# A change to a kernel

A Trainium2 kernel in Tile. Each change is traced through the code before it is run; then its result is given, and at the end why.

## The inputs

From the reference program:

~~~python
D_MODEL = 1024
BATCH = 1
SEQ = 256
DEPTH = 2
GRID_W = 64
CTX_LEN = 256
EPS = 1e-6
ROPE_THETA = 10000.0
Q_BLOCK = 128
FOURIER_WIDTH = D_MODEL // 4
FOURIER_GROUPS = 4
FOURIER_GROUP_DIM = FOURIER_WIDTH // FOURIER_GROUPS
DIFF_WIDTH = D_MODEL - FOURIER_WIDTH
DIFF_HEAD_DIM = 64
DIFF_V_DIM = 2 * DIFF_HEAD_DIM
DIFF_HEADS = DIFF_WIDTH // DIFF_V_DIM
IN_WIDTH_EVEN = 3 * DIFF_WIDTH + FOURIER_WIDTH
ATTN_SCALE = DIFF_HEAD_DIM ** -0.5
LAMBDA_STD = 0.1
CONV_WIDTH = 31
D_FF = -(-8 * D_MODEL // (3 * 256)) * 256
N_A_LAYERS = DEPTH // 2
N_B_LAYERS = DEPTH - N_A_LAYERS
D_RNN = D_MODEL
RG_HEADS = 4
RG_BLOCK = D_RNN // RG_HEADS
CONV_W = 4
RG_C = 8.0
HEAD_DIM = 128
N_HEADS = D_MODEL // HEAD_DIM
D_ATT = N_HEADS * HEAD_DIM
MOBA_BLOCK = 256
MOBA_TOPK = 3
Q_CHUNK = 16
NEG_INF = -1e30
_drawn_inputs = setup_inputs
def setup_inputs(seed=0):
    out = dict(first_inputs(seed))
    for name, value in second_inputs(seed + 1).items():
        if name != "x":
            out[name + "_2"] = value
    return out
def setup_inputs(seed=0):
    import zlib
    import numpy as np
    out = dict(_drawn_inputs(seed))
    spreads = {}
    factors = {'ev_lambda_q2': 8.0,
     'od_pw1_b': 8.0,
     'od_dw_b': 6.042,
     'od_ln_g': 3.55,
     'od_ln_b': 7.726,
     'od_pw2_b': 5.187,
     'norm_g_2': 5.685,
     'rg_conv_b_2': 7.574,
     'rg_b_a_2': 8.0,
     'rg_b_x_2': 8.0,
     'kv_norm_g_2': 8.0,
     'kv_mod_b_2': 8.0,
     'final_norm_g_2': 2.795}
    for name, (base, spread) in spreads.items():
        noise = np.random.default_rng([zlib.crc32(name.encode()), seed]).standard_normal(out[name].shape)
        drawn = base * np.exp(spread * noise) if base else spread * noise
        out[name] = jnp.asarray(drawn.astype(out[name].dtype))
    for name, factor in factors.items():
        out[name] = (out[name] * factor).astype(out[name].dtype)
    return out
~~~

## The kernel

This version passes the check below. Parts that the changes do not touch are left out, as marked.

~~~python
import math
from contextlib import ExitStack, contextmanager
import numpy as np
import concourse.bacc as bacc
import concourse.bass as bass
import concourse.tile as tile
from concourse import mybir
from concourse.bass_utils import run_bass_kernel_spmd
F32 = mybir.dt.float32
F32R = mybir.dt.float32r
AF = mybir.ActivationFunctionType
OP = mybir.AluOpType
AX = mybir.AxisListType
D = 1024
KT = 8
S = 256
FF = 2816
NF = FF // 256
EPS = 1e-6
HD = 6
TAPS = 31
HALO = TAPS // 2
NEG = -1e30
COLS = {}
def _layout():
    off = 0
    for name, n in [
        ("c", 8), ("c_ctx", 8), ("c_2", 8), ("mod_b", 160),
        ("mix_g0", 8), ("mix_g1", 8), ("ffn_g0", 8), ("ffn_g1", 8), ("norm_g20", 8), ("norm_g21", 8),
        ("subln_g", 1), ("lam", 4), ("pw1_b", 16), ("dw_b", 8), ("ln_g", 8), ("ln_b", 8), ("pw2_b", 8),
        ("final_g", 8), ("rg_conv_w", 32), ("rg_conv_b", 8), ("rg_b_a", 8), ("rg_b_x", 8),
        ("rg_lambda", 8), ("kv_norm_g", 8), ("final_norm_g_2", 8), ("dw_w", 256),
    ]:
        COLS[name] = (off, n)
        off += n
    return off
NCOLS = _layout()
def _constants():
# ... lines 39 to 51 left out
    quad = np.tile(np.eye(32, dtype=np.float32), (4, 1))
    ca = np.concatenate([ident, ones, sel, mask, quad], axis=1)
    t = np.arange(S, dtype=np.float64)
    ang = 2.0 * np.pi * (np.outer(t, t) % S) / S
    ct = np.cos(ang).astype(np.float32).reshape(2, 128, S).transpose(1, 0, 2).reshape(128, 2 * S)
    st = np.sin(ang).astype(np.float32).reshape(2, 128, S).transpose(1, 0, 2).reshape(128, 2 * S)
    c = np.arange(64, dtype=np.float64)
    angc = 2.0 * np.pi * (np.outer(c, c) % 64) / 64
    cc = np.zeros((128, 128), np.float32)
    sc = np.zeros((128, 128), np.float32)
    for b in range(2):
        cc[64 * b:64 * b + 64, 64 * b:64 * b + 64] = np.cos(angc) / 128.0
        sc[64 * b:64 * b + 64, 64 * b:64 * b + 64] = -np.sin(angc) / 128.0
    inv = (np.float32(10000.0) ** (-np.arange(0, 32, 2, dtype=np.float32) / np.float32(32))).astype(np.float32)
    row = np.repeat(np.arange(S // 64, dtype=np.float32), 64)
    col = np.tile(np.arange(64, dtype=np.float32), S // 64)
    a32 = np.concatenate([row[:, None] * inv, col[:, None] * inv], axis=-1).astype(np.float32)
    cos = np.tile(np.cos(a32).T, (4, 1)).astype(np.float32)
    sin = np.tile(np.sin(a32).T, (4, 1)).astype(np.float32)
    one_col = np.zeros((128, 64), np.float32)
    one_col[:, 32] = 1.0
    cb = np.concatenate([perm, cos, sin, ct, st, cc, sc, one_col], axis=1)
    return np.ascontiguousarray(ca), np.ascontiguousarray(cb)
CB_OFF = {"perm": (0, 128), "cos": (128, 256), "sin": (384, 256), "ct": (640, 512), "st": (1152, 512),
          "cc": (1664, 128), "sc": (1792, 128), "one_col": (1920, 64)}
NCB = 1984
SEG = {n: i for i, n in enumerate((
    "a0.sh1", "a0.sc1", "a0.g1", "a0.sh2", "a0.sc2", "a0.g2", "a1.sh1", "a1.sc1", "a1.g1", "a1.sh2", "a1.sc2",
    "a1.g2", "m0.sh", "m0.sc", "m0.g", "m1.sh", "m1.sc", "m1.g", "kv.sh", "kv.sc"))}
MV_ORDER = [("pe", "a0.sc1"), ("pe", "a0.sh1"), ("dve", "a0.g1"), ("dve", "a0.sh2"), ("dve", "a0.sc2"),
            ("pe", "a1.sh2"), ("dve", "a0.g2"), ("dve", "a1.sh1"), ("dve", "a1.sc1"), ("dve", "a1.g1"),
            ("pe", "a1.sc2"), ("dve", "m0.sh"), ("pe", "a1.g2"), ("pe", "m0.sc"),
            ("dve", "kv.sh"), ("dve", "kv.sc"), ("dve", "m1.sh"), ("dve", "m1.sc"), ("pe", "m0.g"), ("pe", "m1.g")]
class Weights:
    RAW = 3
    def __init__(self, rawp, hlp, load, split):
        self.rawp, self.load_, self.split_ = rawp, load, split
        self.slots = [("h", hlp)] * 5
        self.chunks, self.raws, self.halves, self.held = [], {}, {}, []
        self.loaded = self.done = self.used = 0
    def add(self, kind, src):
        self.chunks.append((kind, src))
    def load(self, n=1):
        while n and self.loaded < min(len(self.chunks), self.done // 2 + self.RAW):
            raw = self.rawp.tile([128, 2048], F32, name="raw", tag="raw")
            self.load_(raw, self.chunks[self.loaded][1])
            self.raws[self.loaded] = raw
            self.loaded += 1
            n -= 1
    def ahead(self, n=9):
        while n and self.slots and self.done < 2 * self.loaded:
            c, j = divmod(self.done, 2)
            kind = self.chunks[c][0]
            raw = self.raws[c]
            a = 8 if kind != "rows" else 4
            if kind == "cols":
                v = raw.rearrange("p (k m) -> p k m", k=8)[:, :, 128 * j:128 * j + 128]
            else:
                v = raw[:, 1024 * j:1024 * j + 1024].rearrange("p (k m) -> p k m", k=a)
            slot = self.slots.pop(0)
            hi, lo = [slot[1].tile([128, a, 1024 // a], F32R, name=slot[0] + t, tag=slot[0] + t) for t in ("hi", "lo")]
            self.split_(v, hi, lo)
            self.halves[self.done] = (hi, lo, slot)
            self.done += 1
            n -= 1
            if j:
                del self.raws[c]
            self.load(self.RAW)
    def get(self, n=1):
        self.slots += self.held
        self.load(self.RAW)
        self.ahead()
        out = [self.halves.pop(self.used + i) for i in range(n)]
        self.held = [x[2] for x in out]
        self.used += n
        return [x[:2] for x in out]
def body(ctx, tc, A):
    nc = tc.nc
    V, ACT, G, SP, PE = nc.vector, nc.scalar, nc.gpsimd, nc.sync, nc.tensor
    ET = mybir.EngineType
    ctx.enter_context(tc.manual_schedule(engines={ET.PE, ET.SP}))
    consts = ctx.enter_context(tc.tile_pool(name="consts", bufs=1))
    rawp = ctx.enter_context(tc.tile_pool(name="rawp", bufs=3))
    hlp = ctx.enter_context(tc.tile_pool(name="hlp", bufs=5))
    mvp = ctx.enter_context(tc.tile_pool(name="mvp", bufs=3))
    wk = ctx.enter_context(tc.tile_pool(name="wk", bufs=2))
    psm = ctx.enter_context(tc.tile_pool(name="psm", bufs=3, space=bass.MemoryType.PSUM))
    psa = ctx.enter_context(tc.tile_pool(name="psa", bufs=4, space=bass.MemoryType.PSUM))
    psv = ctx.enter_context(tc.tile_pool(name="psv", bufs=1, space=bass.MemoryType.PSUM))
    cols = consts.tile([128, NCOLS], F32, name="cols")
    SP.dma_start(cols, A["cols"])
    ca = consts.tile([128, 424], F32, name="ca")
    G.dma_start(ca, A["ca"])
    xT = consts.tile([128, KT, S], F32, name="xT")
    SP.dma_start(xT, A["xT"])
    def col(name, i=0, n=1):
        o = COLS[name][0] + i
        return cols[:, o:o + n]
    def cview(name):
        o, n = COLS[name]
        return cols[:, o:o + n]
    ident = ca[:, 0:128]
    ones = ca[:, 128:256]
    sel = ca[:, 256:264]
    mask = ca[:, 264:392]
    quad = ca[:, 392:424]
    eps = consts.tile([128, 1], F32, name="eps")
    V.memset(eps, EPS)
    onesd = consts.tile([128, 128], F32, name="onesd")
    V.memset(onesd, 1.0 / D)
    def mm_tile():
        return psm.tile([128, 512], F32, name="mm", tag="mm")
    def acc_tile():
        return psa.tile([128, 512], F32, name="acc", tag="acc")
    def tmp(name="t", w=256, pool=None, bufs=2):
        return (pool or wk).tile([128, w], F32, name=name, tag=f"{name}{w}", bufs=bufs)
    sc = consts.tile([128, 24], F32, name="sc")
    ACT.activation(sc, cols[:, 0:24], AF.Silu)
    st0 = consts.tile([128, KT, 32], F32, name="st0")
    V.tensor_copy(st0[:, :, 0:16], sc[:, 0:8, None].to_broadcast([128, 8, 16]))
    V.tensor_copy(st0[:, :, 16:32], sc[:, 8:16, None].to_broadcast([128, 8, 16]))
    mods = consts.tile([128, len(SEG), 8], F32, name="mods")
    modc = consts.tile([128, 2, 8], F32, name="modc")
    class mv:
        chunks = [(kind, SEG[s], q) for kind, s in MV_ORDER for q in range(4)]
        loaded = used = op = 0
        free = [("mvp", mvp)] * 3
        tiles = {}
        acc = None
        accp = None
        todo = []
        lag = 0
        ready = set()
    def mv_load(n=9):
        while n and mv.free and mv.loaded < len(mv.chunks):
            kind, s, q = mv.chunks[mv.loaded]
            if kind == "dve" and mv.loaded >= mv.used + 2:
                return
            name, pool = mv.free.pop(0)
            w = pool.tile([128, 2, 1024], F32, name=name, tag=name)
            for kk in range(2) if s < 2 and q == 3 else ():
                SP.dma_start(w[:, kk], A["mvw"][s, q, :, kk])
            if s >= 2 or q < 3:
                SP.dma_start(w, A["mvw"][s, q])
            mv.tiles[mv.loaded] = (w, (name, pool))
            mv.loaded += 1
            n -= 1
    def mv_next(kind):
        k, s, q = mv.chunks[mv.used]
        assert k == kind, (k, kind, s)
        if mv.used not in mv.tiles:
            mv_load(1)
        return mv.tiles[mv.used][0], s, q
    def mv_done():
        mv.free.append(mv.tiles.pop(mv.used)[1])
        mv.used += 1
        mv_load()
    def mv_finish(s, ps):
        row = wk.tile([128, 256], F32, name="mvrow", tag="mvrow", bufs=1)
        def out():
            pc = mm_tile()
            for j in range(2):
                PE.matmul(pc[:, 8 * j:8 * j + 8], row[:, 128 * j:128 * j + 128], sel, start=True, stop=True)
            v = pc[:, 0:16].rearrange("p (j g) -> p g j", j=2)
            mb = cview("mod_b").rearrange("p (s g j) -> p s g j", s=len(SEG), g=4)[:, s]
            V.tensor_tensor(out=mods[:, s].rearrange("p (g j) -> p g j", g=4), in0=v[:, 0:4], in1=mb, op=OP.add)
            if s < 2:
                V.tensor_tensor(out=modc[:, s].rearrange("p (g j) -> p g j", g=4), in0=v[:, 4:8], in1=mb, op=OP.add)
            mv.ready.add(s)
        with later():
            ACT.activation(row, ps, AF.Copy)
        mv.todo.insert(0, out)
    def tick():
        if mv.todo:
            mv.todo.pop(0)()
    def flush():
        while mv.todo:
            tick()
    def mod(name):
        if SEG[name] not in mv.ready:
            flush()
        assert SEG[name] in mv.ready, name
        return mods[:, SEG[name]]
    def pump(n):
        for _ in range(n):
            w, s, q = mv_next("pe")
            if q == 0:
                flush()
                mv.ps = psv.tile([128, 256], F32, name="mvps", tag="mvps")
            o = 0 if s < 12 else 16
            for kk in range(2):
                k = 2 * q + kk
                st = st0[:, k] if s < 2 else sc[:, o + k:o + k + 1].to_broadcast([128, 32])
                for g in range(4):
                    PE.matmul(mv.ps[32 * g:32 * g + 32], st, w[:, kk, 256 * g:256 * g + 256],
                              start=(k == 0), stop=(k == KT - 1), skip_group_check=True, tile_position=(0, 32 * g))
            mv_done()
            if q == 3:
                ps = mv.ps
                mv.todo.append(lambda: mv_finish(s, ps))
    def dve_tick(n):
        for _ in range(n):
            if mv.used >= len(mv.chunks) or mv.chunks[mv.used][0] != "dve":
                return
            w, s, q = mv_next("dve")
            kk, half = divmod(mv.op, 2)
            k = 2 * q + kk
            o = 0 if s < 12 else 16
            c = sc[:, o + k:o + k + 1]
            cs = slice(512 * half, 512 * half + 512)
            if k == 0 and half == 0:
                flush()
                mv.acc = mv.accp()
            with later():
                if k == 0:
                    V.tensor_scalar(mv.acc[:, cs], w[:, kk, cs], c, None, op0=OP.mult)
                else:
                    V.scalar_tensor_tensor(out=mv.acc[:, cs], in0=w[:, kk, cs], scalar=c, in1=mv.acc[:, cs],
                                           op0=OP.mult, op1=OP.add)
            mv.op = (mv.op + 1) % 4
            if mv.op == 0:
                mv_done()
                if q == 3:
                    def sums(acc=mv.acc, s=s):
                        ps = psv.tile([128, 256], F32, name="mvps", tag="mvps")
                        for g in range(4):
                            PE.matmul(ps[32 * g:32 * g + 32], ones[:, 0:32], acc[:, 256 * g:256 * g + 256],
                                      start=True, stop=True, skip_group_check=True, tile_position=(0, 32 * g))
                        mv_finish(s, ps)
                    mv.todo += [lambda: None] * mv.lag + [sums]
    crit = []
    @contextmanager
    def later():
        with ExitStack() as st:
            for i in crit:
                st.enter_context(tc.issue_after(i))
            yield
    def gain(name, scale, g):
        t = consts.tile([128, KT], F32, name=name)
        V.scalar_tensor_tensor(out=t, in0=scale, scalar=1.0, in1=g, op0=OP.add, op1=OP.mult)
        return t
    def load(raw, src):
        SP.dma_start(raw.rearrange("p (a b) -> p a b", a=src.shape[1]), src if len(src.shape) == 3 else
                     src.rearrange("p a b -> p (a b)"))
    def split(raw, hi, lo):
        with later():
            ACT.activation(hi, raw, AF.Copy)
            V.tensor_tensor(out=lo, in0=raw, in1=hi, op=OP.subtract)
    W = Weights(rawp, hlp, load, split)
    for c in (3, 4, 5, 0, 1, 2):
# ... lines 302 to 306 left out
    def add_ffn(l):
        for f in range(NF + 1):
            if f < NF:
                W.add("cols", A[f"w13_{l}"][2 * f])
                W.add("cols", A[f"w13_{l}"][2 * f + 1])
            if f:
                W.add("down", A[f"w2_{l}"][f - 1])
# ... lines 314 to 335 left out
    def mm3k(ps, whl, xhl, k, kx, first, last, xs=None):
        hi, lo = whl
        xh, xl = xhl[:2]
        rh = xh[:, kx] if xs is None else xh[:, kx, xs]
        rl = xl[:, kx] if xs is None else xl[:, kx, xs]
        PE.matmul(ps, hi[:, k], rh, start=first, stop=False, skip_group_check=True)
        PE.matmul(ps, hi[:, k], rl, start=False, stop=False, skip_group_check=True)
        PE.matmul(ps, lo[:, k], rh, start=False, stop=last, skip_group_check=True)
    def mm3(pss, whls, xhl, ks=range(KT), xs=None, bank=1, before=None):
        n = len(ks)
        for i, k in enumerate(ks):
            if before:
                before(k)
            for b, (ps, whl) in enumerate(zip(pss, whls)):
                mm3k(ps, whl, xhl, k, k, i == 0 and b % bank == 0, i == n - 1, xs)
    def hilo(hi, lo, t, bias=None):
        if bias is None:
            a = ACT.activation(hi, t, AF.Copy)
            b = V.tensor_tensor(out=lo, in0=t, in1=hi, op=OP.subtract)
        else:
            a = ACT.activation(hi, t, AF.Identity, bias=bias)
            b = V.scalar_tensor_tensor(out=lo, in0=t, scalar=bias, in1=hi, op0=OP.add, op1=OP.subtract)
        return [a.ins, b.ins]
    def project(nblocks, hl, evac, first=2, hook=None, ks=range(KT), before=None, n=0):
# ... lines 360 to 371 left out
    class Sums:
        def __init__(self, n=1, dve=0, weights=None, to=None):
            self.ps = mm_tile()
            self.n, self.pend, self.count, self.at, self.dve, self.acc = n, [], 0, 0, dve, None
            self.w, self.to = weights, to
        def add(self, *ts):
            if self.count < self.dve:
                if self.acc is None:
                    self.acc = ts
                else:
                    to = self.acc if self.to is None else self.to
                    for o, a, t in zip(to, self.acc, ts):
                        V.tensor_tensor(out=o, in0=a, in1=t, op=OP.add)
                    self.acc = to
                if self.count == self.dve - 1:
                    self.pend.append(self.acc)
            else:
                self.pend.append(ts)
            self.count += 1
        def square(self, x):
            sq = tmp("sa", bufs=2) if self.count == 0 and self.dve else tmp("sq", bufs=4)
            ACT.activation(sq, x, AF.Square)
            self.add(sq)
        def pe(self):
            last = KT - max(self.dve - 1, 0) - 1
            for ts in self.pend:
                for i, t in enumerate(ts):
                    for j in range(2):
                        o = self.ps[:, 2 * i + j:2 * i + j + 1] if self.w is None else self.ps[:, j:j + 3:2]
                        r = onesd[:, 0:1] if self.w is None else self.w[:, self.at]
                        PE.matmul(o, t[:, 128 * j:128 * j + 128], r,
                                  start=(self.at == 0 and i + j == 0), stop=(self.at == last), skip_group_check=True)
                self.at += 1
            self.pend = []
    def spread(v, room=acc_tile):
        n = v.shape[1]
        dg = wk.tile([128, 4, 128], F32, name="dg", tag="dg", bufs=1)[:, 0:n]
        for j in range(n):
            V.tensor_scalar(dg[:, j], ident, v[:, j:j + 1], None, op0=OP.mult)
        ps = room()[:, 0:128 * n]
        PE.matmul(ps, ones, dg.rearrange("p a b -> p (a b)"), start=True, stop=True)
        return ps
    def small(n=2):
        return wk.tile([128, n], F32, name="sm", tag=f"sm{n}", bufs=4)
    dum = consts.tile([128, 1], F32, name="dum")
    def preload(func):
        ACT.activation(dum, eps, func)
    def inverse(sums):
        r = small()
        ACT.activation(r, sums.ps[:, 0:2], AF.Sqrt, bias=eps)
        V.reciprocal(r, r)
        return r
    def rstd(sums, fillers=0):
        sums.pe()
        pump(fillers)
        return spread(inverse(sums))
    hn = []
    def htile():
        pool = hn[0]
        hn.reverse()
        hh = pool.tile([128, KT, S + 2], F32R, name="hhi", tag="hhi")
        hl = pool.tile([128, KT, S + 2], F32R, name="hlo", tag="hlo")
        return hh[:, :, 0:S], hl[:, :, 0:S], hh, hl
    def modulated(x, rb, gn, sh, hl, ks=range(KT)):
        hi, lo = hl[:2]
        for k in ks:
            t = tmp("ht")
            V.scalar_tensor_tensor(out=t, in0=x[:, k], scalar=gn[:, k:k + 1], in1=rb, op0=OP.mult, op1=OP.mult)
            last = hilo(hi[:, k], lo[:, k], t, bias=sh[:, k:k + 1])
        return last
    class Raw:
        def __init__(self, g, sh, hl=None):
            self.g, self.sh = g, sh
            self.hl = hl or htile()[2:]
            hi, lo = self.hl
            v = sh[:, :, None].to_broadcast([128, KT, 2])
            ACT.activation(hi[:, :, S:], v, AF.Copy)
            V.tensor_tensor(out=lo[:, :, S:], in0=v, in1=hi[:, :, S:], op=OP.subtract)
        def add(self, n):
            hi, lo = self.hl
            g = self.g[:, n:n + 1]
            ACT.activation(hi[:, n, 0:S], xT[:, n], AF.Identity, scale=g)
            V.scalar_tensor_tensor(out=lo[:, n, 0:S], in0=xT[:, n], scalar=g, in1=hi[:, n, 0:S],
                                   op0=OP.mult, op1=OP.subtract)
        def products(self, sums, chain=inverse):
            ws = W.get(4)
            crit.clear()
            pss = [acc_tile()[:, 0:S + 2] for _ in range(4)]
            def before(k):
                if k == 2:
                    sums.pe()
                    self.r = chain(sums)
                if k == 4:
                    self.rb = spread(self.r, mm_tile)
            mm3(pss, ws, self.hl, before=before)
            return pss
        def normed(self):
            h = htile()
            crit[:] = modulated(xT, self.rb, self.g, self.sh, h)
            self.rs = tmp("sa", bufs=2)
            with later():
                ACT.activation(self.rs, self.rb, AF.Copy)
            return h
        def settle(self, ps):
            t, b = tmp("sq", bufs=4), small(1)
            V.tensor_copy(b, ps[:, S:S + 1])
            V.tensor_tensor(out=t, in0=ps[:, 0:S], in1=self.rs, op=OP.mult)
            return t, b
    def residual(ps, n, gate):
        V.scalar_tensor_tensor(out=xT[:, n], in0=ps, scalar=gate[:, n:n + 1], in1=xT[:, n],
                               op0=OP.mult, op1=OP.add)
    def residual_project(hl, gate, raw=None, ks=range(KT), before=None):
        sums = Sums(1, KT)
        def evac(n, ps):
            residual(ps, n, gate)
            sums.square(xT[:, n])
            if raw:
                raw.add(n)
        preload(AF.Sqrt)
        project(KT, hl, evac, 4, None, ks, before)
        return sums
    def ffn(fp, raw, pss, gate, cols2, hook, following):
        hl = raw.normed()
        acc = []
        sums = nxt = None
        def down(f, ghl):
            nonlocal sums, nxt
            w2 = W.get(2)
            last = f == NF - 1
            order = [(j, n) for j in range(2) for n in range(KT)]
            if last:
                g = mod(gate)
                nxt = following()
                sums = Sums(1, 6) if cols2 is None else Sums(1, 0, cols2)
                order = [(j, n) for m in range(4) for n in (2 * m, 2 * m + 1) for j in range(2)]
            if not acc:
                acc.extend(acc_tile().rearrange("p (a b) -> p a b", a=2) for _ in range(4))
            for i, (j, n) in enumerate(order):
                hi, lo = w2[j]
                o = acc[n // 2][:, n % 2]
                first = f == 0 and j == 0
                fin = last and j == 1
                gh, gl = ghl[0][:, j], ghl[1][:, j]
                PE.matmul(o, hi[:, n], gh, start=(first and n % 2 == 0), stop=False, skip_group_check=True)
                PE.matmul(o, hi[:, n], gl, start=False, stop=False, skip_group_check=True)
                PE.matmul(o, lo[:, n], gh, start=False, stop=fin, skip_group_check=True)
                if last and i % 4 == 3:
                    sums.pe()
                    for n in (i // 2 - 1, i // 2):
                        residual(acc[n // 2][:, n % 2], n, g)
                        sums.square(xT[:, n])
                        nxt.add(n)
        prev = None
        for f in range(NF):
            gh = fp.tile([128, 2, 256], F32R, name="gh", tag="gh", bufs=2)
            gl = fp.tile([128, 2, 256], F32R, name="gl", tag="gl", bufs=2)
            def evac(j, ps):
                s = tmp("fs")
                ACT.activation(s, ps[:, 0:256], AF.Silu)
                g = tmp("fg")
                V.tensor_tensor(out=g, in0=s, in1=ps[:, 256:512], op=OP.mult)
                hilo(gh[:, j], gl[:, j], g)
            if f == 0:
                for j in range(2):
                    t, b = raw.settle(pss[2 * j])
                    s = tmp("fs")
                    ACT.activation(s, t, AF.Silu, bias=b)
# ... lines 539 to 556 left out
            if f == NF - 1:
                preload(AF.Sqrt)
            if prev is not None:
                down(*prev)
                hook()
# ... lines 562 to 564 left out
    with ExitStack() as p1:
        l0 = p1.enter_context(tc.tile_pool(name="l0", bufs=1, reuse_waits="tile"))
        ksb = l0.tile([128, HD * 512], F32, name="ksb", tag="ksb").rearrange("p (a b) -> p a b", a=HD)
        qz = l0.tile([128, HD * 512], F32, name="qz", tag="qz").rearrange("p (a c b) -> p a c b", a=HD, c=2)
        fsb = l0.tile([128, 2, 256], F32, name="fsb")
        fw = l0.tile([128, 2, 128], F32, name="fw")
        vsb = l0.tile([128, 3072], F32, name="vsb", tag="vsb").rearrange("p (a b) -> p a b", a=4)
        cb = l0.tile([128, KT * (S + 2)], F32, name="cb", tag="cb")
        def cbv(name):
            o, n = CB_OFF[name]
            return cb[:, o:o + n]
# ... lines 576 to 593 left out
        with ExitStack() as p0:
            cxp = p0.enter_context(tc.tile_pool(name="cxp", bufs=1, reuse_waits="tile"))
            hh = cxp.tile([128, KT, 512], F32R, name="h0hi")
            hl_ = cxp.tile([128, KT, 512], F32R, name="h0lo")
# ... lines 598 to 608 left out
            lp = l0.tile([128, 2], F32, name="lp")
# ... lines 610 to 612 left out
            le = l0.tile([128, 2], F32, name="le")
            ACT.activation(le, pl[:, 0:2], AF.Exp)
            lam = l0.tile([128, 1], F32, name="lam")
            V.scalar_tensor_tensor(out=lam, in0=le[:, 0:1], scalar=0.2, in1=le[:, 1:2], op0=OP.add, op1=OP.subtract)
            e = consts.tile([128, 8], F32, name="e")
            z = consts.tile([128, 8], F32, name="z")
            z2 = consts.tile([128, 8], F32, name="z2")
            pz = consts.tile([128, 8], F32, name="pz")
            sp4 = consts.tile([128, 8], F32, name="sp4")
            nsp4 = consts.tile([128, 8], F32, name="nsp4")
            sp2 = consts.tile([128, 8], F32, name="sp2")
# ... lines 624 to 639 left out
            hb = consts.tile([128, 2, 8], F32, name="hb")
# ... lines 641 to 652 left out
            vacc = cxp.tile([128, 1024], F32, name="vacc")
            mv.accp = lambda: vacc
            def rope(src, outs):
                pr = mm_tile()[:, 0:256]
                PE.matmul(pr, cbv("perm"), src, start=True, stop=True)
                t1 = tmp("rp1", pool=cxp)
                V.tensor_tensor(out=t1, in0=src, in1=cbv("cos"), op=OP.mult)
                t2 = tmp("rp2", pool=cxp, bufs=1)
                V.tensor_tensor(out=t2, in0=pr, in1=cbv("sin"), op=OP.mult)
                for (p0_, p1_, o) in outs:
                    V.tensor_tensor(out=o, in0=t1[p0_:p1_], in1=t2[p0_:p1_], op=OP.add)
            pend = []
            def ropes():
                while pend:
                    rope(*pend.pop(0))
            pk = [mm_tile(), mm_tile()]
            mm3(pk, W.get(2), (hh, hl_))
            crit.clear()
            for h in range(HD):
# ... lines 672 to 679 left out
                ACT.activation(kr, ps[:, 256:512], AF.Copy)
                pend.append((kr, [(0, 128, ksb[:, h, 256:512])]))
                tick()
                dve_tick(3 if h else 0)
            for h in range(HD):
# ... lines 685 to 688 left out
                ACT.activation(kr, ps, AF.Copy)
                pend.append((kr, [(0, 64, qz[0:64, h, 0]), (64, 128, qz[64:128, h, 1])]))
                tick()
                dve_tick(2)
            def rows(ws, tb, hh, hl_):
                ps = mm_tile()[:, 0:256]
                ts = slice(128 * tb, 128 * tb + 128)
                for k in range(KT):
                    hi, lo = ws[k // 4]
                    PE.matmul(ps, hh[:, k, ts], hi[:, k % 4], start=(k == 0), stop=False)
                    PE.matmul(ps, hh[:, k, ts], lo[:, k % 4], start=False, stop=False)
                    PE.matmul(ps, hl_[:, k, ts], hi[:, k % 4], start=False, stop=(k == KT - 1))
                return ps
            for c in range(4):
                ws = W.get(2)
                for tb in (range(4) if c < 3 else range(2, 4)):
# ... lines 705 to 711 left out
                    dve_tick(2)
            while mv.chunks[mv.used][0] == "dve":
                dve_tick(1)
            flush()
        with ExitStack() as p2:
            at = p2.enter_context(tc.tile_pool(name="at", bufs=2, reuse_waits="tile"))
            osb = at.tile([128, HD, 256], F32, name="osb", tag="osb", bufs=1)
            pss = psv.tile([128, 256], F32, name="mvps", tag="mvps")[0:32]
            sg = at.tile([128, 1], F32, name="sg", tag="sg", bufs=1)
# ... lines 721 to 723 left out
            def scores(i):
                h, qb = divmod(i, 2)
                p = at.tile([128, 2, 512], F32, name="p", tag="p")
                s = at.tile([128, 8], F32, name="s", tag="s", bufs=4)
                for c in range(2):
                    sp_ = acc_tile()
                    PE.matmul(sp_, qz[:, h, c, 128 * qb:128 * qb + 128], ksb[:, h], start=True, stop=True)
                    V.tensor_reduce(out=s[:, c:c + 1], in_=sp_, axis=AX.X, op=OP.max)
                    V.tensor_scalar(s[:, 2 + c:3 + c], s[:, c:c + 1], -0.125, None, op0=OP.mult)
                    ACT.activation(p[:, c], sp_, AF.Exp, bias=s[:, 2 + c:3 + c], scale=0.125,
                                   accum_out=s[:, 4 + c:5 + c])
                half[i] = (p, s)
            def combine(i):
                p, s = half[i]
                V.reciprocal(s[:, 6:8], s[:, 4:6])
                V.tensor_scalar(s[:, 7:8], s[:, 7:8], lam, None, op0=OP.mult)
                V.tensor_scalar(p[:, 1], p[:, 1], s[:, 7:8], None, op0=OP.mult)
                V.scalar_tensor_tensor(out=p[:, 0], in0=p[:, 0], scalar=s[:, 6:7], in1=p[:, 1],
                                       op0=OP.mult, op1=OP.subtract)
            def turn(i):
                h, qb = divmod(i, 2)
                p, _ = half.pop(i)
                if qb == 0:
                    aTs[h] = at.tile([128, 4, 256], F32, name="aT", tag="aT")
                pt = mm_tile()
                for kb in range(4):
                    PE.transpose(pt[:, 128 * kb:128 * kb + 128], p[:, 0, 128 * kb:128 * kb + 128], ident)
                ACT.activation(aTs[h][:, :, 128 * qb:128 * qb + 128], pt.rearrange("p (a b) -> p a b", a=4), AF.Copy)
            sqs = {}
            def values(h):
                aT = aTs.pop(h)
                po = mm_tile()[:, 0:256]
                for kb in range(4):
                    PE.matmul(po, vsb[:, kb, 128 * h:128 * h + 128], aT[:, kb], start=(kb == 0), stop=(kb == 3))
                ACT.activation(osb[:, h], po, AF.Copy)
                sqs[h] = tmp("sq", bufs=4)
                ACT.activation(sqs[h], osb[:, h], AF.Square)
            def squares(h):
                PE.matmul(pss, cbv("one_col")[:, 32 - h:64 - h], sqs.pop(h), start=(h == 0), stop=(h == HD - 1),
                          skip_group_check=True)
            ct = cbv("ct").rearrange("p (a b) -> p a b", a=2)
            stt = cbv("st").rearrange("p (a b) -> p a b", a=2)
            pqs, pzs = [], []
            def times(cbk):
# ... lines 768 to 773 left out
                if cbk == 0:
                    t = at.tile([128, 512], F32, name="pqs", tag="pqs", bufs=1)
                else:
                    t = wk.tile([128, 4, 128], F32, name="dg", tag="dg", bufs=1).rearrange("p a b -> p (a b)")
                ACT.activation(t, pq, AF.Copy)
                pqs.append(t)
            def channels(cbk):
                pz = mm_tile()[:, 0:256]
                PE.matmul(pz, cbv("cc"), pqs[cbk][:, 0:256], start=True, stop=False)
                PE.matmul(pz, cbv("sc"), pqs[cbk][:, 256:512], start=False, stop=True)
                zs = tmp("fs")
                ACT.activation(zs, pz, AF.Copy)
                pzs.append(zs)
            def groups(cbk):
                pf = mm_tile()[:, 0:256]
                PE.matmul(pf, fw[:, cbk], pzs[cbk], start=True, stop=True)
                t = tmp("fg")
                ACT.activation(t, pf, AF.Copy)
                hilo(oh[:, HD + cbk], ol[:, HD + cbk], t)
            def subln(h):
                pb = mm_tile()[:, 0:256]
                PE.matmul(pb, ident[0:32, h:h + 1].to_broadcast([32, 128]), rr[0:32], start=True, stop=True)
                t = tmp("ht")
                V.scalar_tensor_tensor(out=t, in0=osb[:, h], scalar=sg, in1=pb, op0=OP.mult, op1=OP.mult)
                hilo(oh[:, h], ol[:, h], t)
            NH = 2 * HD
# ... lines 800 to 814 left out
            oh = l0.tile([128, HD * 512], F32R, name="oh", tag="ksb")[:, 0:KT * S]
            ol = l0.tile([128, HD * 512], F32R, name="ol", tag="qz")[:, 0:KT * S]
# ... lines 817 to 823 left out
            rt = at.tile([128, 256], F32, name="rt", tag="rt", bufs=1)
            ACT.activation(rt[0:32], pss, AF.Sqrt, bias=eps[0:32], scale=1.0 / 128)
            rr = at.tile([128, 256], F32, name="rr", tag="rr", bufs=1)
            V.reciprocal(rr[0:32], rt[0:32])
            rh = l0.tile([128, 3072], F32R, name="rh", tag="vsb")[:, 0:KT * (S + 2)]
            rl = l0.tile([128, KT * (S + 2)], F32R, name="rl", tag="cb")
# ... lines 830 to 834 left out
    hn += [ctx.enter_context(tc.tile_pool(name=f"hn{i}", bufs=1, reuse_waits="tile")) for i in range(2)]
    mvx = ctx.enter_context(tc.tile_pool(name="mvx", bufs=1, reuse_waits="tile"))
    mv.free.append(("mvx", mvx))
    W.slots.append(("x", mvx))
    mv_load()
    with tc.tile_pool(name="f0", bufs=1, reuse_waits="tile") as fp:
        mv.accp = lambda: fp.tile([128, 1024], F32, name="vacc", tag="vacc")
        raw, sums = ffn(fp, raw, pss, "a0.g2", None, lambda: dve_tick(2),
                        lambda: Raw(gain("g1", mod("a1.sc1"), cview("mix_g1")), mod("a1.sh1")))
        while mv.chunks[mv.used][0] == "dve":
            dve_tick(1)
    pss = raw.products(sums)
    hl = raw.normed()
    with ExitStack() as p3:
        cv = p3.enter_context(tc.tile_pool(name="cv", bufs=1, reuse_waits="tile"))
        mv.accp = lambda: cv.tile([128, 1024], F32, name="vacc", tag="vacc")
        PADW = 288
        XW = S + 28
        up = cv.tile([128, 3, PADW], F32, name="up")
        G.memset(up, 0.0)
        vv = cv.tile([128, KT, S], F32, name="vv")
# ... lines 856 to 858 left out
        def glu(n, pa, pg, ba=None, bg=None):
            ba = pw1b[:, n:n + 1] if ba is None else ba
            bg = pw1b[:, 8 + n:9 + n] if bg is None else bg
            sg = tmp("fs")
            ACT.activation(sg, pg, AF.Sigmoid, bias=bg)
            V.scalar_tensor_tensor(out=up[:, n % 3, HALO:HALO + S], in0=pa, scalar=ba, in1=sg,
                                   op0=OP.add, op1=OP.mult)
            x4 = cv.tile([128, 4, XW], F32, name="x4", tag="x4", bufs=3)
            for t in range(4):
                SP.dma_start(x4[32 * t:32 * t + 32], up[:, n % 3, t:t + XW])
            x4s[n] = x4
        def taps(n):
            w4 = cv.tile([128, 4, 8, 32], F32, name="w4", tag="w4", bufs=2)
            with later():
                V.tensor_tensor(out=w4, in0=quad[:, None, None, :].to_broadcast([128, 4, 8, 32]),
                                in1=dww[:, n, :, :, None].to_broadcast([128, 4, 8, 32]), op=OP.mult)
            w4s[n] = w4
        macc = cv.tile([128, 256], F32, name="macc")
        s4 = cv.tile([128, 256], F32, name="s4")
        sq0 = cv.tile([128, 256], F32, name="sq0")
        sums = Sums(2, KT - 1, to=(macc, sq0))
        def center(n):
            V.tensor_tensor(out=vv[:, n], in0=vv[:, n], in1=s4, op=OP.subtract)
            sq = tmp("sq", bufs=4)
            ACT.activation(sq, vv[:, n], AF.Square)
            sums.add(vv[:, n], sq)
        def conv(n):
            x4, w4 = x4s.pop(n), w4s.pop(n)
            pc = acc_tile()[:, 0:256]
            for r in range(8):
# ... lines 889 to 898 left out
        def shift():
            pm = mm_tile()[:, 0:256]
            PE.matmul(pm, onesd, macc, start=True, stop=True)
            ACT.activation(s4, pm, AF.Copy, scale=2.0)
# ... lines 903 to 927 left out
        gb = cv.tile([128, KT], F32, name="gb")
        V.tensor_tensor(out=gb, in0=gate, in1=cview("pw2_b"), op=OP.mult)
# ... lines 930 to 943 left out
        V.tensor_tensor(out=var, in0=m2, in1=m2, op=OP.mult)
        V.tensor_tensor(out=var, in0=sums.ps[:, 2:4], in1=var, op=OP.subtract)
        ACT.activation(var, var, AF.Sqrt, bias=eps)
        V.reciprocal(rn[:, 0:2], var)
        V.scalar_tensor_tensor(out=rn[:, 2:4], in0=m2, scalar=-1.0, in1=rn[:, 0:2], op0=OP.mult, op1=OP.mult)
        rnb = spread(rn)
        pump(1)
        sh, sl, _, _ = htile()
# ... lines 952 to 961 left out
        raw = Raw(gain("gf1", mod("a1.sc2"), cview("ffn_g1")), mod("a1.sh2"))
        sums = residual_project((sh, sl), gate, raw)
    with tc.tile_pool(name="f1", bufs=1, reuse_waits="tile") as fp:
        mv.accp = lambda: fp.tile([128, 1024], F32, name="vacc", tag="vacc")
        fg = cview("final_g")
        fg2 = consts.tile([128, KT, 2], F32, name="fg2")
        V.memset(fg2, 1.0 / D)
        V.tensor_tensor(out=fg2[:, :, 1], in0=fg2[:, :, 1], in1=fg, op=OP.mult)
        V.tensor_tensor(out=fg2[:, :, 1], in0=fg2[:, :, 1], in1=fg, op=OP.mult)
        def following():
            g2 = gain("g2", mod("m0.sc"), cview("norm_g20"))
            V.tensor_tensor(out=g2, in0=g2, in1=fg, op=OP.mult)
            return Raw(g2, mod("m0.sh"))
        pss = raw.products(sums)
        raw, sums = ffn(fp, raw, pss, "a1.g2", fg2, lambda: dve_tick(2), following)
        while mv.chunks[mv.used][0] == "dve":
            dve_tick(1)
    r1c = small()
    def chain(sums):
        r = small()
        V.tensor_scalar(r, sums.ps[:, 0:2], EPS, EPS * EPS, op0=OP.mult, op1=OP.add)
        V.tensor_tensor(out=r, in0=r, in1=sums.ps[:, 2:4], op=OP.add)
        ACT.activation(r, r, AF.Sqrt)
        V.reciprocal(r, r)
        ACT.activation(r1c, sums.ps[:, 0:2], AF.Sqrt, bias=eps)
        V.reciprocal(r1c, r1c)
        return r
    pss = raw.products(sums, chain)
    hl = raw.normed()
    with ExitStack() as p4:
        rg = p4.enter_context(tc.tile_pool(name="rg", bufs=1, reuse_waits="tile"))
        ub = rg.tile([128, KT, S + 3], F32, name="ub")
        G.memset(ub[:, :, 0:3], 0.0)
        cu = rg.tile([128, KT, S], F32, name="cu")
        av = rg.tile([128, KT, S], F32, name="av")
        a2 = rg.tile([128, KT, S], F32, name="a2")
        tv = ub.rearrange("p k s -> p (k s)")[:, 0:KT * S].rearrange("p (k s) -> p k s", k=KT)
        uh, ul, _, _ = htile()
        cw = cview("rg_conv_w").rearrange("p (k t) -> p k t", k=KT)
        last = []
        def evac_u(n, ps):
            if n < 4:
                t, b = raw.settle(ps)
                ACT.activation(ub[:, n, 3:3 + S], t, AF.Identity, bias=b)
                ps = ub[:, n, 3:3 + S]
            else:
                ACT.activation(ub[:, n, 3:3 + S], ps, AF.Copy)
            ACT.activation(cu[:, n], ps, AF.Identity, scale=cw[:, n, 3:4], bias=col("rg_conv_b", n))
            for t in range(3):
                V.scalar_tensor_tensor(out=cu[:, n], in0=ub[:, n, t:t + S], scalar=cw[:, n, t:t + 1],
                                       in1=cu[:, n], op0=OP.mult, op1=OP.add)
            last[:] = hilo(uh[:, n], ul[:, n], cu[:, n])
        for n in range(4):
            evac_u(n, pss[n])
        pump(4)
        project(KT, hl, evac_u, 1, n=4)
        r1 = spread(r1c)
        wax = W.get(4)
        bv = cu
        crit[:] = last
        def gates(n):
            hd, j = divmod(n, 2)
            ps = mm_tile()
            mm3([ps[:, 0:256]], [wax[j]], (uh, ul), (2 * hd, 2 * hd + 1))
            mm3([ps[:, 256:512]], [wax[2 + j]], (uh, ul), (2 * hd, 2 * hd + 1))
            th = tmp("fs")
            ACT.activation(th, ps[:, 0:256], AF.Tanh, bias=hb[:, 0, n:n + 1], scale=0.5)
            th2 = tmp("fg")
            ACT.activation(th2, ps[:, 256:512], AF.Tanh, bias=hb[:, 1, n:n + 1], scale=0.5)
            V.tensor_scalar(av[:, n], th, 1.0, sp4[:, n:n + 1], op0=OP.add, op1=OP.mult)
            V.scalar_tensor_tensor(out=bv[:, n], in0=th2, scalar=1.0, in1=cu[:, n], op0=OP.add, op1=OP.mult)
        def decay(n0, n1):
            for t, f, c in ((a2, AF.Exp, -2.0), (tv, AF.Tanh, 1.0), (av, AF.Exp, -1.0)):
                ACT.activation(t[:, n0:n1], av[:, n0:n1], f, scale=c)
            for n in range(n0, n1, 2):
                V.scalar_tensor_tensor(out=tv[:, n:n + 2], in0=a2[:, n:n + 2], scalar=1.0, in1=tv[:, n:n + 2],
                                       op0=OP.add, op1=OP.mult)
        for n in range(KT):
            gates(n)
            if n in (3, 5, 7):
                decay({3: 0, 5: 4, 7: 6}[n], n + 1)
        for n in range(KT):
            with later():
                V.scalar_tensor_tensor(out=xT[:, n], in0=xT[:, n], scalar=fg[:, n:n + 1], in1=r1,
                                       op0=OP.mult, op1=OP.mult)
        ACT.activation(tv, tv, AF.Sqrt, scale=0.25)
        hn.reverse()
        yh, yl, _, _ = htile()
        def evac_g(n, ps):
            V.tensor_tensor(out=bv[:, n], in0=tv[:, n], in1=bv[:, n], op=OP.mult)
            hs = tmp("fs")
            V.tensor_tensor_scan(hs, av[:, n], bv[:, n], 0.0, OP.mult, OP.add)
            sg = tmp("fg")
            ACT.activation(sg, ps, AF.Silu)
            V.tensor_tensor(out=hs, in0=hs, in1=sg, op=OP.mult)
            hilo(yh[:, n], yl[:, n], hs)
        project(KT, hl, evac_g, first=1)
        raw = Raw(gain("gk", mod("kv.sc"), cview("kv_norm_g")), mod("kv.sh"))
        sums = residual_project((yh, yl), mod("m0.g"), raw)
    ga = gain("ga", mod("m1.sc"), cview("norm_g21"))
    sha = mod("m1.sh")
    pss = raw.products(sums)
    hk = raw.normed()
    with ExitStack() as p5:
        ab = p5.enter_context(tc.tile_pool(name="ab", bufs=2, reuse_waits="tile"))
        ha = htile()
        pump(4)
        assert mv.used == len(mv.chunks)
        kk, vb, qq = [mvp.tile([128, 2, 1024], F32, name="mvp", tag="mvp") for _ in range(3)]
        kk, qq = [t.rearrange("p a (k s) -> p (a k) s", s=S) for t in (kk, qq)]
        for n in range(4):
            t, b = raw.settle(pss[n])
            ACT.activation(kk[:, n], t, AF.Identity, bias=b)
        modulated(xT, raw.rs, ga, sha, ha)
        project(KT, hk, lambda n, ps: ACT.activation(kk[:, n], ps, AF.Copy), 1, n=4)
        project(KT, ha, lambda n, ps: ACT.activation(qq[:, n], ps, AF.Copy), 1)
        oh = ab.tile([128, KT, S], F32R, name="oh", bufs=1)
        ol = ab.tile([128, KT, S], F32R, name="ol", bufs=1)
        sm = 128.0 ** -0.5
        probs, pTs, sgs = {}, {}, {}
        def scores2(h):
            s = ab.tile([128, 8], F32, name="s2", tag="s2", bufs=6)
            ps = []
            for qb in range(2):
                w = 128 * (qb + 1)
                sp_ = acc_tile()[:, 0:w]
                PE.matmul(sp_, qq[:, h, 128 * qb:128 * qb + 128], kk[:, h, 0:w], start=True, stop=True)
                p = ab.tile([128, 256], F32, name="p2", tag="p2", bufs=8)[:, 0:w]
                if qb:
                    V.tensor_copy(p[:, 0:128], sp_[:, 0:128])
                V.tensor_tensor(out=p[:, w - 128:w], in0=sp_[:, w - 128:w], in1=mask, op=OP.add)
                V.tensor_reduce(out=s[:, 4 * qb:4 * qb + 1], in_=p, axis=AX.X, op=OP.max)
                V.tensor_scalar(s[:, 4 * qb + 1:4 * qb + 2], s[:, 4 * qb:4 * qb + 1], -sm, None, op0=OP.mult)
                ACT.activation(p, p, AF.Exp, bias=s[:, 4 * qb + 1:4 * qb + 2], scale=sm,
                               accum_out=s[:, 4 * qb + 2:4 * qb + 3])
                ps.append(p)
            probs[h] = (ps, s)
        def norm2(h):
            ps, s = probs[h]
            for qb in range(2):
                V.reciprocal(s[:, 4 * qb + 3:4 * qb + 4], s[:, 4 * qb + 2:4 * qb + 3])
                V.tensor_scalar(ps[qb], ps[qb], s[:, 4 * qb + 3:4 * qb + 4], None, op0=OP.mult)
        def turn2(h):
            ps, s = probs.pop(h)
            pt = mm_tile()
            for qb in range(2):
                for kb in range(qb + 1):
                    PE.transpose(pt[:, 256 * kb + 128 * qb:256 * kb + 128 * qb + 128],
                                 ps[qb][:, 128 * kb:128 * kb + 128], ident)
            pT = ab.tile([128, 2, 256], F32, name="pT", tag="pT")
            ACT.activation(pT[:, 0], pt[:, 0:256], AF.Copy)
            ACT.activation(pT[:, 1, 128:256], pt[:, 384:512], AF.Copy)
            pTs[h] = pT
        def values2(h):
            pT = pTs.pop(h)
            po = mm_tile()[:, 0:256]
            hs_ = slice(128 * h, 128 * h + 128)
            PE.matmul(po, vb[:, 0, hs_], pT[:, 0], start=True, stop=False, skip_group_check=True)
            PE.matmul(po[:, 128:256], vb[:, 1, hs_], pT[:, 1, 128:256], start=False, stop=True, skip_group_check=True)
            t = tmp("ht")
            V.tensor_tensor(out=t, in0=sgs.pop(h), in1=po, op=OP.mult)
            hilo(oh[:, h], ol[:, h], t)
        def gate2(h):
            ps = mm_tile()[:, 0:256]
            mm3([ps], W.get(1), ha)
            sg = tmp("fg")
            ACT.activation(sg, ps, AF.Silu)
            sgs[h] = sg
        scores2(0)
        scores2(1)
        norm2(0)
        for c in range(4):
            ws = W.get(2)
            for tb in range(2):
                ps = rows(ws, tb, *hk[:2])
                ACT.activation(vb[:, tb, 256 * c:256 * c + 256], ps, AF.Copy)
            norm2(2 * c + 1)
            turn2(2 * c)
# ... lines 1140 to 1151 left out
        sums = residual_project((oh, ol), mod("m1.g"))
# ... lines 1153 to 1159 left out
def _chunks(w):
    k, n = w.shape
    return w.reshape(8, 128, n // 256, 256).transpose(2, 1, 0, 3)
def _col(v):
    return np.asarray(v).reshape(-1, 128).T
# ... lines 1165 to 1215 left out
def kernel(**inputs):
    arrays = _layout_inputs(inputs)
    nc = bacc.Bacc("TRN2", target_bir_lowering=False, num_devices=1)
    A = {k: nc.dram_tensor(f"{k}_d", v.shape, mybir.dt.from_np(v.dtype), kind="ExternalInput").ap()
         for k, v in arrays.items()}
    A["out"] = nc.dram_tensor("out_d", (KT, 128, S), F32, kind="ExternalOutput").ap()
    with tile.TileContext(nc) as tc, ExitStack() as ctx:
        body(ctx, tc, A)
    r = run_bass_kernel_spmd(nc, [{f"{k}_d": v for k, v in arrays.items()}], core_ids=[0])
    y = r.results[0]["out_d"]
    return np.ascontiguousarray(y.reshape(D, S).T.reshape(1, S, D))
~~~

## The check

Each version is built for the chip and then run in the instruction-level simulator with its race detector on. The run must end, and the outputs must be finite and agree with the reference within bounds. A version can fail by a data race, a semaphore race, a deadlock, NaN or inf, wrong values, a read of memory that it has not written, or a refusal by the build. The simulator fills memory that was never written with NaN and refuses most reads of bytes that still belong to an earlier tile. Tile gives a tile its slot at its first write; tiles of one tag take their slots in the order in which the code first writes them, while other ready work may be reordered; a deadlock over slots is found when the kernel is built. The race detector takes semaphore waits and drains, with what follows from them, as order. Queue order serves between TensorE's matmuls and transposes, except in the row-tile case below; on another engine it does not order a compute instruction's write after an earlier compute instruction's read, whatever the distance. It also counts as data races, when nothing orders them, two engines on one PSUM bank and 32-partition quadrant, reads included; two matmuls from different row tiles of one tiling mode into one bank and quadrant; and two Pool instructions in which different Q7 cores both read or both write the same 16 partitions, the cores being counted from each operand's start partition. A wait on an engine's compute instruction covers its earlier compute instructions. Most reads of SBUF or PSUM bytes last written under another tensor's name are refused, padding included.

## Change 1, to the kernel above

~~~diff
--- before.py
+++ after.py
@@ -109,7 +109,12 @@
             else:
                 v = raw[:, 1024 * j:1024 * j + 1024].rearrange("p (k m) -> p k m", k=a)
             slot = self.slots.pop(0)
-            hi, lo = [slot[1].tile([128, a, 1024 // a], F32R, name=slot[0] + t, tag=slot[0] + t) for t in ("hi", "lo")]
+            if slot[0] == "mvp":
+                t = slot[1].tile([128, 2, 1024], F32R, name="mvp", tag="mvp")
+                hi, lo = [t[:, i].rearrange("p (k m) -> p k m", k=a) for i in range(2)]
+            else:
+                hi, lo = [slot[1].tile([128, a, 1024 // a], F32R, name=slot[0] + t, tag=slot[0] + t)
+                          for t in ("hi", "lo")]
             self.split_(v, hi, lo)
             self.halves[self.done] = (hi, lo, slot)
             self.done += 1
@@ -203,7 +208,7 @@
             mv_load(1)
         return mv.tiles[mv.used][0], s, q
     def mv_done():
-        mv.free.append(mv.tiles.pop(mv.used)[1])
+        (mv.free if mv.used != 8 else W.slots).append(mv.tiles.pop(mv.used)[1])
         mv.used += 1
         mv_load()
     def mv_finish(s, ps):
@@ -461,7 +466,7 @@
                 if k == 2:
                     sums.pe()
                     self.r = chain(sums)
-                if k == 4:
+                if k == 4 - (sums.w is None):
                     self.rb = spread(self.r, mm_tile)
             mm3(pss, ws, self.hl, before=before)
             return pss
@@ -474,8 +479,9 @@
             return h
         def settle(self, ps):
             t, b = tmp("sq", bufs=4), small(1)
-            V.tensor_copy(b, ps[:, S:S + 1])
-            V.tensor_tensor(out=t, in0=ps[:, 0:S], in1=self.rs, op=OP.mult)
+            with later():
+                V.tensor_copy(b, ps[:, S:S + 1])
+                V.tensor_tensor(out=t, in0=ps[:, 0:S], in1=self.rs, op=OP.mult)
             return t, b
     def residual(ps, n, gate):
         V.scalar_tensor_tensor(out=xT[:, n], in0=ps, scalar=gate[:, n:n + 1], in1=xT[:, n],
~~~

### Trace

1. The diff, hunk by hunk.
 - `Weights.ahead`: a slot named "mvp" gives one F32R tile `[128, 2, 1024]` of pool and tag `mvp`, viewed as `hi` and `lo`. Other slots keep their two tags.
 - `mv_done`: when `mv.used` is 8, the slot of that chunk goes to `W.slots` and not to `mv.free`.
 - `products`: `spread` moves from k = 4 to k = 3 when `sums.w is None`. It touches one `mm` bank and `dg`.
 - `settle`: its two VectorE operations go under `later()`, so they are issued after the instructions in `crit`.

2. The views. For "cols" or "down", a = 8: `t[:, i]` is `[128, 1024]` and becomes `[128, 8, 128]`. For "rows", a = 4 gives `[128, 4, 256]`. These are the shapes of the old tiles. The split writes `hi` with ScalarE and `lo` with VectorE, both in SBUF, and the matmuls read both as F32R after those writes, under the same tile name. A tile is 2 * 1024 * 4 = 8 KiB per partition, the same as the F32 `mvp` tile, so the pool does not grow. The local `t` does not clash with the comprehension variable. The operands are legal.

3. Which slot is handed over? Chunks 0 to 3 are `a0.sc1`, 4 to 7 are `a0.sh1`, and 8 to 11 are `a0.g1`, of kind "dve". Chunk 8 is finished by `dve_tick` in `p0`, whose last loop consumes the "dve" chunks up to 19. The `mvx` slot enters `mv.free` only after `p2`, so the slot moved is `("mvp", mvp)`. Afterwards the stream has 2 `mvp` slots and W has 6, or 7 once `("x", mvx)` is appended. Can `mv` starve? For "dve" chunks `mv.loaded >= mv.used + 2` already caps it at two, and `mv_next` finds a free slot when nothing is loaded. While the modulation stream runs, live tiles of tag `mvp` number at most 2 + 1 = 3, and `bufs=3`. This part holds.

4. The `spread` at k = 3. `self.r` is made at k = 2, before k = 3 in the same loop, and `self.rb` is read only in `normed`, after `products`. `KT` is 8, so `before(3)` is called. TensorE may stall on `dg`, but the producers (`sums.pe()`, then `chain`) are earlier on its queue. For `fg2` sums `w` is not None and k = 4 remains. No change in values.

5. `settle` under `later()`. Are the instructions in `crit` able to wait on `settle`? `crit` holds the last `hilo` pair of `modulated`, which reads `xT`, `rb`, gains and shifts and writes an `hhi`/`hlo` tile. None of them needs the `acc` banks that `settle` frees, and `rb` lies in an `mm` bank. In `p4`, `crit[:] = last` comes after the four settled blocks. In `p5`, `settle` precedes `modulated(xT, raw.rs, ga, sha, ha)`. No cycle shows here; part of `ffn` is left out, but its printed `settle` calls come after `raw.normed()`.

6. Who else uses tag `mvp`? In `p5`, after `assert mv.used == len(mv.chunks)`: `kk, vb, qq = [mvp.tile([128, 2, 1024], F32, name="mvp", tag="mvp") for _ in range(3)]`. These take all three slots. The assertion shows that the stream is exhausted, so its two slots are free for good. The third one is no longer the stream's. Does W give it back? `get` does `self.slots += self.held`, and `ahead` pops slots again while halves remain. No printed line removes the `mvp` entry from `W.slots`, and the diff adds none. So W keeps taking tiles of this tag as long as it has halves to split.

7. How many halves remain? After `raw.products(sums)` has taken four of the key blocks, `project(KT, hk, ..., 1, n=4)` needs 4 more, `project(KT, ha, ...)` 8, the `rows` loop 4 * 2 = 8, `gate2` 8 and `residual_project` 8: 36 halves. The seven slots rotate first in, first out, so about every seventh half is an `mvp` tile; call these X.

8. First trips in `p5`. At most seven halves are split ahead, so one X is live when `kk` is first written by the `Identity` activation on `kk[:, 0]`. Live: X, `kk`. A new X follows each old one as the projects advance. `qq` is first written in the second project: X, `kk`, `qq`, three slots. So far it can still run, since each X is released by its matmuls before the next is written.

9. The middle trip, `c = 0` of the rows loop. `ws = W.get(2)` first runs `ahead`, which fills the free slots; with raws loaded, two halves are in use and five wait, and one of the seven is X. Only then comes `ACT.activation(vb[:, tb, ...], ps, AF.Copy)`, the first write of `vb`. Slots of the tag are held by `kk`, `qq` and X, and `vb` comes after X in first-write order, so the copy waits for X to be released.
 - X among the five waiting halves: its matmuls are later on the TensorE queue, which is under `manual_schedule`. The two `rows` results hold two of the three `mm` banks until `vb` can be written, and `turn2(0)` takes the third. `values2(0)` reads `vb`, whose first write waits for X, whose matmul can be behind it. Where it is, that closes a cycle.
 - X one of the two halves of `ws`: the `rows` matmuls finish and release it, and `vb` takes the slot. This branch survives the first trip.

10. The surviving branch, later. Now `kk`, `qq` and `vb` hold all three slots, and the next X comes seven halves on, in the `rows`/`gate2` sequence. It cannot be written until one of them is released: `kk` and `qq` after `scores2(7)`, `vb` after `values2(7)`. `values2(7)` reads `sgs.pop(7)`, made by `gate2(7)` from W, so `vb` cannot be released before the `gate2` weights. Whether `kk` and `qq` could be depends on where lines 1140 to 1151 put `scores2`; they are left out. An X used before that point on TensorE waits for a later instruction of the same queue.

11. Could other results come sooner? Any reuse is ordered by slot waits that Tile generates, so a stale read or race does not follow; the excess shows as a wait that is not met. The earlier phases have at most three live tiles, as step 3 found.

12. Weighing. Hunks 3 and 4 look sound, and the `mvp` loan is sound until `p5`. There four tiles compete for three slots, three of them long-lived, and W never drops its entry. The exact half that falls on X depends on chunk lists that are left out, but nearly every alignment blocks `vb` or a later weight tile. The forecast is a deadlock over slots of tag `mvp`, expected to be found when the kernel is built.

Verdict before the run: it deadlocks (chance of passing: 5 in 100).

### Result

The version deadlocked.

~~~text
DeadlockException: Deadlock detected!
Tile mvp_9808 (needed by I-10320, InstActivation from kernel.py::1143) is waiting for a slot of tag 'mvp' (without tag= or offset=, a tile's tag is its name) of pool 'mvp' (bufs=3); all of that tag's slots are held by mvp_10292, mvp_9807, mvp_9809.
Tile hhi_10485 (needed by I-10487, InstActivation from kernel.py::303) is waiting for a slot of tag 'hhi' (without tag= or offset=, a tile's tag is its name) of pool 'hlp' (bufs=5); all of that tag's slots are held by hhi_10160, hhi_10192, hhi_10222, hhi_10359, hhi_10365.
Tile raw_10557 (needed by I-10558, InstDMACopy from kernel.py::299) is waiting for a slot of tag 'raw' (without tag= or offset=, a tile's tag is its name) of pool 'rawp' (bufs=3); all of that tag's slots are held by raw_10226, raw_10363, raw_10434.
If the tiles on a line above must be live at the same time, raise bufs= for their tag or give some of them another tag.
  line 1228, in kernel: with tile.TileContext(nc) as tc, ExitStack() as ctx:
~~~

## Trying a fix

Steps 6 and 9 found this: X is `mvp_10292`, beside `kk` (`mvp_9807`) and `qq` (`mvp_9809`); `I-10320` is the first copy into `vb` (`mvp_9808`). The `hhi` and `raw` lines follow. W must retire its `mvp` entry once `p5` begins, keeping the loan before that.

~~~diff
--- before.py
+++ after.py
@@ -85,4 +85,5 @@
 class Weights:
     RAW = 3
+    lent = True
     def __init__(self, rawp, hlp, load, split):
         self.rawp, self.load_, self.split_ = rawp, load, split
@@ -100,4 +101,6 @@
             n -= 1
     def ahead(self, n=9):
+        if not self.lent:
+            self.slots = [x for x in self.slots if x[0] != "mvp"]
         while n and self.slots and self.done < 2 * self.loaded:
             c, j = divmod(self.done, 2)
@@ -1074,4 +1077,5 @@
         pump(4)
         assert mv.used == len(mv.chunks)
+        W.lent = False
         kk, vb, qq = [mvp.tile([128, 2, 1024], F32, name="mvp", tag="mvp") for _ in range(3)]
         kk, qq = [t.rearrange("p a (k s) -> p (a k) s", s=S) for t in (kk, qq)]
~~~

After `products` holds four of seven slots, at most three halves wait, so a last X is used within the four halves of the `hk` project, before `vb` is written. Every later entry is filtered out, leaving six slots, as before the change. Space is unchanged. The remaining risk is a second fault behind this one, such as `settle` under `later()` or a left-out line that counts on seven slots; it seems small. Chance of passing: 88 in 100.

The patched version passed the check.

The run confirms that ending the loan as `p5` begins lets the build finish and the values agree; it was not run on a chip. The patch cures the fault and keeps the loan, the earlier `spread` and `settle` under `later()`. It gives up the weights' seventh slot from `p5` on. The bound of three waiting halves was counted, not measured, and the four halves of the `hk` project rest partly on lines of `project` that are left out; left-out lines that split weights caused no fault.

## Why change 1 failed

A slot lent to a user that recycles it is taken again for each new tile, and each of those tiles holds it until its own last use, here the matmuls of a weight half. The rule comes from how Tile gives slots: each tile takes one at its first write, and three long-lived tiles under `bufs=3` leave no room for a fourth. Before the change only the modulation stream shared the tag, and `assert mv.used == len(mv.chunks)` showed it finished.

On a chip. The build stops while the instructions are being ordered, so no program exists and nothing reaches a chip.

The trace in hindsight. The forecast before the run was right. Step 6 decided it, by noticing that the weights never give the `mvp` entry back; step 9 named `vb` as the tile left out.

Step 4 is false in "the producers (`sums.pe()`, then `chain`) are earlier on its queue": only `sums.pe()` issues on TensorE, while `chain` and the writes of `dg` run on ScalarE and VectorE. The conclusion survives.

Step 8 goes too far in "so one X is live when `kk` is first written": after `products` only three halves wait, and none of them need be X. The half on X may be one whose matmuls in `products` are already done. Its conclusion, that the build is not blocked there, survives.

The result settles that `vb` is the blocked tile while a weight half holds the third slot. The case of step 10, `vb` in place and a later weight tile blocked, was not reached. No `mm` tile is named by the message. The 36 halves of step 7 rested partly on `project`, most of whose lines are left out. The patched version passed with hunks 3 and 4 of the change in place, which agrees with step 12.

To carry over. When a change lends a slot of one tag to a second user that keeps recycling it, find every later allocation under that tag and count the long-lived tiles plus the borrower's against `bufs`. Then check whether the borrower's release stands behind the waiting write, through an ordered queue, a chain of waits or both.
